# A change to a kernel

A Trainium2 kernel in raw Bass. Each change is traced through the code before it is run; then its result is given, and at the end why.

## The inputs

From the reference program:

~~~python
D_MODEL = 1024
BATCH = 1
SEQ = 1024
DEPTH = 1
DEC_BATCH = 8
DEC_SEQ = 1
PAST_LEN = 8192
PAGE_SIZE = 128
MIX_WIDTH = D_MODEL
SB_WIDTH = MIX_WIDTH // 2
SSM_WIDTH = MIX_WIDTH - SB_WIDTH
SB_HEAD_DIM = 64
SB_HEADS = SB_WIDTH // SB_HEAD_DIM
SB_BIAS_INIT = -8.0
SSM_GROUP = 16
SSM_GROUPS = SSM_WIDTH // SSM_GROUP
SSM_STATE = 64
D_FF = 2816
N_MEM = 256
X_HEADS = 4
X_HEAD_DIM = D_MODEL // X_HEADS
Q_BLOCK = 128
EPS = 1e-6
DT_MIN = 0.001
DT_MAX = 0.1
A_RE_CLIP = -1e-4
kernel_name = 'hymba_stickbreak_s5_macaron_step'
F32 = jnp.float32
~~~

The reference program's inputs, by name, type and shape:

~~~text
x_prompt: float32 [1, 1024, 1024]
x_sample: float32 [8, 1, 1024]
cache_k: float32 [1, 640, 128, 8, 64]
cache_v: float32 [1, 640, 128, 8, 64]
state_ssm_re: float32 [1, 8, 32, 64]
state_ssm_im: float32 [1, 8, 32, 64]
cache_mem_k: float32 [1, 8, 256, 4, 256]
cache_mem_v: float32 [1, 8, 256, 4, 256]
page_table: int32 [8, 64]
mem_prompt: float32 [1, 256, 1024]
g_ffn1: float32 [1, 1024]
w_ffn1_gate: float32 [1, 1024, 2816]
w_ffn1_up: float32 [1, 1024, 2816]
w_ffn1_down: float32 [1, 2816, 1024]
g_mix: float32 [1, 1024]
w_in: float32 [1, 1024, 2048]
sb_bias: float32 [1, 8]
ssm_a_re: float32 [1, 32, 64]
ssm_a_im: float32 [1, 32, 64]
ssm_log_dt: float32 [1, 32]
ssm_b_re: float32 [1, 32, 64, 16]
ssm_b_im: float32 [1, 32, 64, 16]
ssm_c_re: float32 [1, 32, 16, 64]
ssm_c_im: float32 [1, 32, 16, 64]
ssm_d: float32 [1, 512]
w_glu: float32 [1, 512, 512]
b_glu: float32 [1, 512]
g_sb_out: float32 [1, 512]
g_ssm_out: float32 [1, 512]
w_out: float32 [1, 1024, 1024]
g_xattn: float32 [1, 1024]
g_mem: float32 [1, 1024]
w_xq: float32 [1, 1024, 1024]
w_xk: float32 [1, 1024, 1024]
w_xv: float32 [1, 1024, 1024]
w_xo: float32 [1, 1024, 1024]
g_ffn2: float32 [1, 1024]
w_ffn2_gate: float32 [1, 1024, 2816]
w_ffn2_up: float32 [1, 1024, 2816]
w_ffn2_down: float32 [1, 2816, 1024]
g_final: float32 [1024]
~~~

## The kernel

This version passes the check below. Parts that the changes do not touch are left out, as marked.

~~~python
import math
from contextlib import ExitStack
import concourse.bass as bass
from concourse import mybir
from concourse.alu_op_type import AluOpType as ALU
F32 = mybir.dt.float32
F32R = mybir.dt.float32r
I32 = mybir.dt.int32
ACT = mybir.ActivationFunctionType
AX = mybir.AxisListType
ds = bass.ds
P = 128
EPS = 1e-6
KD = 8
NP = 1024
NS = 8
NT = NP + NS
D = 1024
# ... lines 19 to 21 left out
PROMPT_TILES = [(0, 512), (512, 512)]
# ... lines 23 to 26 left out
class Stream:
    def __init__(self, k, name, width=D, more=()):
        self.k, self.width = k, width
        self.slots = [k.raw[:, r] for r in range(RAW_RING)] + list(more)
        self.ring = len(self.slots)
        self.begun = name in k.landed_ahead
        self.landed = list(k.landed_ahead[name]) if self.begun else []
        self.landed += [k.sem(f"{name}_landed{r}") for r in range(len(self.landed), self.ring)]
        self.hi_done = k.sem(f"{name}_hi_done")
        self.lo_done = k.sem(f"{name}_lo_done")
# ... lines 37 to 40 left out
    def load(self, eng, n, c, src, shape=None):
        if self.begun and isinstance(n, int) and n < RAW_RING:
            return
        eng.wait_ge(self.lo_done, n + 1)
        s = self.slot(n, c)
        dst = self.slots[s][:, 0:self.width]
        if shape:
            dst = dst.rearrange("p (k m) -> p k m", k=shape)
        eng.dma_start(dst, src).then_inc(self.landed[s], 16)
# ... lines 50 to 53 left out
    def hi(self, act, n, c, turn, free=None, used=None):
        s = self.slot(n, c)
        act.wait_ge(self.landed[s], 16 * (n // self.ring + 1 if isinstance(n, int) else turn))
        if free is not None:
            act.wait_ge(free, used)
        act.activation(self.k.whi[c % W_RING][:, 0:self.width], self.slots[s][:, 0:self.width], ACT.Copy).then_inc(self.hi_done, 1)
    def lo(self, dve, n, c):
        dve.wait_ge(self.hi_done, n + 1)
        dve.tensor_tensor(self.k.wlo[c % W_RING][:, 0:self.width], self.slots[self.slot(n, c)][:, 0:self.width],
                          self.k.whi[c % W_RING][:, 0:self.width].bitcast(F32), ALU.subtract).then_inc(self.lo_done, 1)
# ... lines 64 to 80 left out
class Late:
    def __init__(self, k, name, tiles, src, gain, hi, lo, square=None, acc=None, root=None, mean=None, banks=(), blocks=KD,
                 first=1):
        self.k, self.tiles, self.src, self.gain, self.blocks, self.first_sums = k, tiles, src, gain, blocks, first
        self.has_root = root is not None
        self.hi_, self.lo_, self.square_, self.acc, self.root, self.mean_, self.banks = hi, lo, square, acc, root, mean, banks
        self.hi_done, self.lo_done, self.squared, self.added, self.summed, self.averaged, self.rooted, self.inverse = (
            k.sem(f"{name}_{s}") for s in ("hi_done", "lo_done", "squared", "added", "summed", "averaged", "rooted", "inverse"))
# ... lines 89 to 91 left out
    def count(self):
        return len(self.tiles) * self.blocks
    def hi(self, act, m):
        t, k, t0, n = self.at(m)
        act.activation(self.hi_[:, k, t0:t0 + n], self.src(k, t0, n), ACT.Copy, scale=self.gain(k)).then_inc(self.hi_done, 1)
    def lo(self, v, m):
        t, k, t0, n = self.at(m)
        v.wait_ge(self.hi_done, m + 1)
        v.scalar_tensor_tensor(out=self.lo_[:, k, t0:t0 + n], in0=self.src(k, t0, n), scalar=self.gain(k),
                               in1=self.hi_[:, k, t0:t0 + n].bitcast(F32), op0=ALU.mult, op1=ALU.subtract).then_inc(self.lo_done, 1)
    def operand(self, pe, t, k):
        pe.wait_ge(self.lo_done, t * self.blocks + k + 1)
    def squares(self, act, t):
        t0, n = self.tiles[t]
# ... lines 106 to 112 left out
    def adds(self, v, t):
# ... lines 114 to 121 left out
    def sums(self, pe, t):
        n = self.tiles[t][1]
        pe.wait_ge(self.added, (t + 1) * (self.blocks - 1))
        if t >= len(self.banks):
            pe.wait_ge(self.averaged, t - len(self.banks) + 1)
        pe.matmul(self.k.ps[self.banks[t % len(self.banks)]][:, 0:n], self.k.ones[:, :], self.acc[:, t, 0:n],
                  start=True, stop=True).then_inc(self.summed, 1)
    def roots(self, act, t):
        t0, n = self.tiles[t]
        act.wait_ge(self.summed, t + 1)
        act.activation(self.mean_[:, t, 0:n], self.k.ps[self.banks[t % len(self.banks)]][:, 0:n], ACT.Copy, scale=1.0 / (self.blocks * P),
                       bias=EPS).then_inc(self.averaged, 1)
        act.wait_ge(self.averaged, t + 1)
        act.activation(self.root[:, t0:t0 + n], self.mean_[:, t, 0:n], ACT.Abs_reciprocal_sqrt).then_inc(self.rooted, 1)
    def invert(self, v, t):
        t0, n = self.tiles[t]
# ... lines 138 to 146 left out
        t0, n = self.tiles[t]
        return self.root[:, t0:t0 + n]
class Final:
# ... lines 150 to 154 left out
    def __init__(self, k, tiles, acc, square):
        self.k, self.tiles, self.acc, self.square = k, tiles, acc, square
        self.flat = acc[:, :, :].rearrange("p t n -> p (t n)")
        self.scaled = k.place("y_T", [P, KD, NT], 0)
        self.rows = k.place("y_rows", [P, 9, D], 32.25)
        self.mean, self.root, self.step = (k.at(f"y_{n}", [P, 9]) for n in ("mean", "root", "step"))
        self.gained, self.squared, self.added, self.summed, self.averaged, self.rooted, self.inverse, self.turned, self.out_act, \
            self.out_dve, self.stored = (k.sem(f"y_{s}") for s in (
# ... lines 163 to 165 left out
    def square_of(self, act, m):
        t, k = divmod(m, KD)
        t0, n = self.tiles[t]
# ... lines 169 to 171 left out
        act.activation(self.square[:, j % 2, 0:n] if k else self.acc[:, t, 0:n], self.k.xT[:, k, t0:t0 + n], ACT.Square).then_inc(self.squared, 1)
    def gain_of(self, act, m):
        t, k = divmod(m, KD)
        t0, n = self.tiles[t]
        act.activation(self.scaled[:, k, t0:t0 + n], self.k.xT[:, k, t0:t0 + n], ACT.Copy,
                       scale=self.k.gains[:, 5, k:k + 1]).then_inc(self.gained, 1)
    def add_of(self, v, m):
# ... lines 179 to 181 left out
        if k:
# ... lines 183 to 185 left out
            v.tensor_tensor(self.acc[:, t, 0:n], self.acc[:, t, 0:n], self.square[:, j % 2, 0:n], ALU.add).then_inc(self.added, 1)
    def sums(self, pe, g):
        b, m, p = self.GROUPS[g]
        pe.wait_ge(self.added, self.TILES_BEFORE[g] * (KD - 1))
        if 0 < g < 3:
            pe.wait_ge(self.averaged, g)
        for j in range(b, b + m):
            i = pe.matmul(self.k.ps[self.SUM_BANK[g]][0:p, j:j + 1], self.flat[:, j * P:j * P + p], self.k.ones[:, 0:1], start=True, stop=True)
        i.then_inc(self.summed, 1)
    def roots(self, act, g):
        b, m, p = self.GROUPS[g]
        act.wait_ge(self.summed, g + 1)
        act.activation(self.mean[0:p, b:b + m], self.k.ps[self.SUM_BANK[g]][0:p, b:b + m], ACT.Copy, scale=1.0 / D, bias=EPS).then_inc(self.averaged, 1)
        act.wait_ge(self.averaged, g + 1)
        act.activation(self.root[0:p, b:b + m], self.mean[0:p, b:b + m], ACT.Abs_reciprocal_sqrt).then_inc(self.rooted, 1)
    def invert(self, v, g):
# ... lines 202 to 210 left out
    def turn(self, pe, b):
        p = self.rows_of(b)
        pe.wait_ge(self.gained, self.TILES_BEFORE[self.GROUP_OF[b]] * KD)
        for half in range(2):
# ... lines 215 to 220 left out
            i.then_inc(self.turned, 1)
    def out_by_act(self, act, b):
        p = self.rows_of(b)
        act.wait_ge(self.turned, 2 * b + 1)
        act.wait_ge(self.inverse, 3 * self.GROUP_OF[b] + 3)
        act.activation(self.rows[0:p, b, 0:512], self.k.ps[2 * b % self.BANKS][0:p, :], ACT.Copy, scale=self.root[0:p, b:b + 1]).then_inc(self.out_act, 1)
    def out_by_dve(self, v, b):
        p = self.rows_of(b)
        v.wait_ge(self.turned, 2 * b + 2)
# ... lines 230 to 240 left out
    def act(self, act):
        self.roots(act, 0)
        self.roots(act, 1)
        for b in range(9):
            self.out_by_act(act, b)
            if b == 3:
                self.roots(act, 2)
                self.roots(act, 3)
    def dve(self, v):
        self.invert(v, 0)
        self.invert(v, 1)
        for b in range(9):
            self.out_by_dve(v, b)
            if b == 3:
                self.invert(v, 2)
                self.invert(v, 3)
    def sp(self, sp):
        o = self.k.o
        for b in range(9):
            sp.wait_ge(self.out_act, b + 1)
            sp.wait_ge(self.out_dve, b + 1)
            dst = o["y_prompt"][b * P:(b + 1) * P, :] if b < 8 else o["y_sample"]
# ... lines 263 to 269 stand in the diff
        self.summed = k.sem(f"{name}_summed")
        self.drained = k.sem(f"{name}_drained")
        assert 6 * len(tiles) % len(banks) == 0 and (count < 12 or count % 6 >= 3)
    def bank(self, c, t):
        return self.banks[(c * len(self.tiles) + t) % len(self.banks)]
# ... lines 275 to 284 left out
    def credits_drain(self, eng):
        eng.sem_inc(self.drained, len(self.banks))
    def act(self, act, drain=None, ahead=True, beside=None):
        T = len(self.tiles)
        def hi(n, c, turn):
            self.w.hi(act, n, c, turn, self.summed, n * T + T)
        def step(n, c, turn):
            self.half = turn - 1
            if drain:
                for t, (t0, size) in enumerate(self.tiles):
                    act.wait_ge(self.summed, n * T + (t + 1 + W_RING * T))
                    drain(n, c, t, t0, size, self.bank(c, t))
            if not isinstance(n, int) or n + 3 < self.count:
                hi(n + 3, (c + 3) % 6, turn + ((c + 3) // 2 - c // 2))
            if beside:
                beside(n)
        if ahead:
            self.act_ahead(act)
        self.units(act, step)
    def weight_at(self, m):
# ... lines 305 to 311 stand in the diff
        for m in range(self.late.count()):
            if (n := self.weight_at(m)) is not None:
                self.w.hi(act, n, n, n // 2 + 1)
            self.late.hi(act, m)
        if self.late.has_root:
            for t in range(len(self.tiles)):
                self.late.squares(act, t)
# ... lines 319 to 325 stand in the diff
        self.w.lo(v, 0, 0)
        later = {self.late.count() - 4: 1, self.late.count() - 1: 2}
        for m in range(self.late.count()):
            self.late.lo(v, m)
            if m in later:
                self.w.lo(v, later[m], later[m])
        if self.late.has_root:
            for t in range(len(self.tiles)):
                self.late.adds(v, t)
    def dve(self, v, drain=None, ahead=True, beside=None):
        T = len(self.tiles)
# ... lines 337 to 343 stand in the diff
            if not isinstance(n, int) or n + 3 < self.count:
                self.w.lo(v, n + 3, (c + 3) % 6)
            if beside:
                beside(n)
        if ahead:
            self.dve_ahead(v)
        self.units(v, step)
    def pe(self, pe, beside=None):
        T = len(self.tiles)
        pe.sem_inc(self.summed, W_RING * T)
        def step(n, c, turn):
            self.w.ready(pe, n)
            for t, (t0, size) in enumerate(self.tiles):
                pe.wait_ge(self.drained, n * T + (t + 1))
# ... lines 358 to 371 stand in the diff
        self.units(pe, step)
class Timetable:
    PER_GROUP = 12
# ... lines 375 to 386 left out
        b, at = divmod(t, self.PERIOD)
# ... lines 388 to 396 left out
        b, at = divmod(t - self.VALUES - (self.PERIOD - 1), self.PERIOD)
# ... lines 398 to 406 left out
class Decode:
# ... lines 408 to 410 left out
    VR = 8
    def __init__(self, k, name):
# ... lines 413 to 438 left out
        self.sums = k.sem(f"{name}_sums")
# ... lines 440 to 446 left out
        self.stored = k.sem(f"{name}_stored")
# ... lines 448 to 463 left out
    def prepare(self, pool):
# ... lines 465 to 469 left out
        for c in range(4):
            rows = self.mask[32 * c:32 * c + 32, :]
# ... lines 472 to 569 left out
    def weigh(self, pe, n):
        b, quad = divmod(n, 16)
# ... lines 572 to 587 left out
class LastKeys:
# ... lines 589 to 594 left out
    def __init__(self, k, q, pages):
        self.k, self.q, self.pages = k, q, pages
        at = lambda name, shape, kb: k.nc.alloc_sbuf_tensor_at(name, shape, F32, offset=k.x_offset + kb * 1024)
        self.kt = at("last_kt", [P, self.KR, self.KC * 512], 0)
        self.z = at("last_z", [P, 512], 16)
        self.keys = k.a["cache_k"].rearrange("g p n -> p g n")
        self.tables_in, self.times_q, self.scored = (k.sem(f"last_{s}") for s in ("tables_in", "times_q", "scored"))
        self.k_in = [k.sem(f"last_k_in{r}") for r in range(self.KR)]
# ... lines 603 to 605 left out
    def load(self, pool, late, prepare):
# ... lines 607 to 632 left out
class LastWeights:
    PAGES = 64
    BANK = 7
    def __init__(self, k, z):
        at = lambda name, shape, kb: k.nc.alloc_sbuf_tensor_at(name, shape, F32, offset=k.x_offset + int(kb * 1024))
        self.k, self.z = k, z
        self.zb, self.e, self.later_sb = (at(f"last_{n}", [P, 512], kb) for n, kb in (("zb", 22), ("e", 24), ("later", 26)))
        self.tri, self.bias = at("last_tri", [P, P], 28), at("last_bias", [P, NS], 28.5)
        self.bias_in, self.consts, self.biased, self.kept, self.softplus_done = (
            k.sem(f"lastw_{s}") for s in ("bias_in", "consts", "biased", "kept", "softplus"))
# ... lines 643 to 669 left out
        self.sums, self.later, self.within, self.logw = (self.k.sem(f"lastw_{s}") for s in ("sums", "later", "within", "logw"))
    def page_sums(self, pe):
        pe.matmul(self.k.ps[self.BANK], self.k.ones[:, :], self.e[:, :], start=True, stop=True).then_inc(self.sums, 1)
    def later_pages(self, v):
        last = 8 * (self.PAGES - 1)
        bank = self.k.ps[self.BANK]
# ... lines 676 to 690 left out
class Values:
    VR = 16
    FIRST = Timetable.WEIGHED_HERE
    COUNT = NS - FIRST
    BANKS = (6, 7)
    def __init__(self, k, vt, w, own, mask, pages):
        self.k, self.vt, self.w, self.own, self.mask, self.pages = k, vt, w, own, mask, pages
        self.values = k.a["cache_v"].rearrange("g p n -> p g n")
        self.v_used, self.own_done, self.columns_done, self.stored, self.exped = (
            k.sem(f"late_v_{s}") for s in ("used", "own_done", "columns", "stored", "exped"))
        self.v_in = [k.sem(f"late_v_in{r}") for r in range(self.VR)]
# ... lines 702 to 704 left out
    OTHERS = range(VR, COUNT * 64)
# ... lines 706 to 709 left out
    def make_mask(pool, mask, made):
        pool.memset(mask[:, :], 1.0).then_inc(made, 1)
        for c in range(4):
            rows = mask[32 * c:32 * c + 32, :]
# ... lines 714 to 719 left out
    def load(self, eng, parity, pages):
        for n in pages[parity::2]:
            if n >= self.VR:
                eng.wait_ge(self.v_used, n // 4 - self.VR // 4 + 1)
            page = eng.value_load(self.pages[0:1, n:n + 1], min_val=0, max_val=639)
            eng.dma_start(self.vt[:, n % self.VR], self.values[:, ds(page, 1), :]).then_inc(self.v_in[n % self.VR], 16)
    def weigh(self, pe, n):
        b, quad = divmod(n, 16)
# ... lines 728 to 751 left out
class Kernel:
    def __init__(self, nc, a, o):
        self.nc, self.a, self.o = nc, a, o
        self.ctx = ExitStack()
        self.cursor = (nc.sbuf_base + 31) // 32 * 32
        self.persistent()
    def sem(self, name):
        return self.nc.alloc_semaphore(name=name)
    def at(self, name, shape, dt=F32):
# ... lines 761 to 775 left out
        self.ident = self.at("ident", [P, P])
        self.ones = self.at("ones", [P, P])
        self.gains = self.at("gains", [P, 7, KD])
        self.b_glu = self.at("b_glu", [P, 4])
        self.osT = self.at("osT", [P, 4, NS])
        self.psum = self.ctx.enter_context(nc.psum_tensor("banks", [P, 8 * 512], F32))
        self.ps = [self.psum[:, b * 512:(b + 1) * 512] for b in range(8)]
        self.arena = self.cursor
        self.ssm_angle, self.ssm_ck, self.ssm_gt, self.ssm_rot, self.ssm_early, self.ssm_states = 13, 60, 66, 210, 18, 46
# ... lines 785 to 795 left out
        self.rows_ahead = self.sem("rows_ahead")
# ... lines 797 to 815 left out
    def samples_ahead(self):
        nc, a, o, ps, place = self.nc, self.a, self.o, self.ps, self.place
# ... lines 818 to 820 left out
        self.hhi = place("a_hhi", [P, KD, NP], 0, F32R)
        self.hlo = place("a_hlo", [P, KD, NP], 32, F32R)
# ... lines 823 to 848 left out
        rows = place("a_rows", [P, 4, P], 62)
# ... lines 850 to 880 left out
        at = {item: n for n, item in enumerate(order)}
# ... lines 882 to 894 left out
        with nc.Block() as block:
# ... lines 896 to 953 left out
            def _(act):
# ... lines 955 to 966 left out
                def take(item, *moves):
                    act.wait_ge(q["turned"], at[item] + 1)
                    for out, in_ in moves:
                        ins = act.activation(out, in_, ACT.Copy)
                    ins.then_inc(q["taken"], 1)
# ... lines 972 to 979 left out
                def squares(tb):
                    act.wait_ge(xp_in[tb % 4], 16 * (tb // 4 + 1))
                    for h in range(2):
                        m = 2 * tb + h
                        if m:
                            act.wait_ge(q["p_squared"], m)
                        act.activation(unused[:, :], xp[:, tb % 4, h * 512:(h + 1) * 512], ACT.Square,
                                       accum_out=ss[:, tb, h:h + 1]).then_inc(q["p_squared"], 1)
# ... lines 988 to 1023 left out
                def hi(m):
                    t, k = divmod(m, KD)
                    act.wait_ge(q["p_scaled"], m + 1)
                    if m == 0:
                        act.wait_ge(q["stored_ck"], 32)
                        act.wait_ge(q["stored_kernels"], 48)
                    act.activation(self.hhi[:, k, t * 512:(t + 1) * 512], scaled[:, m % 2], ACT.Copy).then_inc(q["p_hi"], 1)
# ... lines 1031 to 1247 left out
                def sums(j):
                    pe.wait_ge(q["squared"], j + 1)
                    for k in range(KD):
                        i = mm(SUMS, self.ones[:, :], sq[:, k * NS:(k + 1) * NS], start=k == 0, stop=k == KD - 1)
                    i.then_inc(q["sums"], 1)
# ... lines 1253 to 1363 left out
    def ffn1(self):
        nc, a, ps = self.nc, self.a, self.ps
        self.cursor = self.arena
        name, tiles, gate, up, down = "ffn", PROMPT_TILES, a["w_ffn1_gate"], a["w_ffn1_up"], a["w_ffn1_down"]
        T, N, GROUPS, DOWNS, DR = 2, NP, FF // 256, 2 * KD, 2
        plan = Timetable()
        hhi, hlo = self.hhi, self.hlo
        self.cursor += 2 * 4 * KD * N
        ghi = self.at(f"{name}_ghi", [P, 2, N], F32R)
# ... lines 1373 to 1375 left out
        GATE, UP = (0, 1), (2, 3)
# ... lines 1377 to 1413 left out
                def load(n):
                    if n < len(units):
                        src, parts = weight_unit(n)
                        w.load(sp, n, n % 6, src, parts)
# ... lines 1418 to 1445 left out
                def hi(n):
                    w.hi(act, n, n % 6, n // 2 + 1, *(freed(n) if n >= 3 else (None, None)))
# ... lines 1448 to 1597 left out
                unit_tile("gate", 0, 0, 0)
                unit_tile("gate", 0, 0, 1)
# ... lines 1600 to 1605 left out
                            unit_tile("gate", i + 1, 0, at - 6)
# ... lines 1607 to 1612 left out
    def seven_operands(self, name):
        H, KH = NT // 2, KD // 2
        block = KH * H * 4 / 1024
        where = {"b11": (4, 5), "t2": (6, 7), "t3": (0, 1), "t4": (2, 12), "b21": (3, 8), "t1": (9, 13), "b22": (10, 11)}
        hi = [self.place(f"{name}_{x}_hi", [P, KH, H], block * h, F32R) for x, (h, _) in where.items()]
        lo = [self.place(f"{name}_{x}_lo", [P, KH, H], block * l, F32R) for x, (_, l) in where.items()]
        sums = {x: self.place(f"{name}_{x}", [P, KH, H], block * (16 if x == "t3" else l)) for x, (_, l) in where.items()}
        return hi, lo, [sums[x] for x in where], self.place(f"{name}_acc", [P, 3, 344], 14 * block)
    def seven_ahead(self, proj, gain):
        tiles = ALL_TILES
        H, KH = NT // 2, KD // 2
        B11, T2, T3, T4, _, T1, _ = range(7)
        hi, lo, total, acc = self.seven = self.seven_operands("ffn2")
        b12 = self.place("xo_next_b12", [P, KH, H], 15 * KH * H * 4 / 1024)
        square = self.place("xo_next_square", [P, 3, 344], 14 * KH * H * 4 / 1024 + 4.03125)
# ... lines 1628 to 1631 left out
        def act(eng):
            def beside(n):
# ... lines 1634 to 1647 left out
        def dve(v):
            def beside(n):
# ... lines 1650 to 1678 left out
    def ffn_by_seven(self, name, gate, up, down, gain):
        a, ps = self.a, self.ps
        tiles = ALL_TILES
        T, N = len(tiles), NT
        GROUPS = FF // 256
        TILES_DOWN = KD * T
        H, S, KH = NT // 2, NT // 4, KD // 2
# ... lines 1686 to 1690 left out
        ghi = self.at(f"{name}_ghi", [P, 2, N], F32R)
# ... lines 1692 to 1702 left out
        late = Late(self, f"{name}_n", tiles, None, None, None, None, None, acc, root, mean, [6, 7])
        final = Final(self, tiles, y_acc, y_square)
# ... lines 1705 to 1734 left out
        with self.nc.Block() as block:
# ... lines 1736 to 1749 left out
            def _(act):
# ... lines 1751 to 1789 left out
                def operand(b, src, scale=lambda k: 1.0):
# ... lines 1791 to 1847 left out
            def _(v):
                def low(i, ph, o):
                    n = 7 * ph + o
                    v.wait_ge(w_hi, i * LOS + (n + 1))
                    ins = v.tensor_tensor(half_slot(self.wlo, n), SOURCE[o], half_slot(self.whi, n).bitcast(F32), ALU.subtract)
# ... lines 1853 to 2002 left out
            def _(pe):
# ... lines 2004 to 2023 left out
                def body(i, last):
                    first = is_first(i)
# ... lines 2026 to 2069 left out
    def project_in(self):
# ... lines 2071 to 2074 left out
        hhi = self.at("in_hhi", [P, KD, NP], F32R)
        hlo = self.at("in_hlo", [P, KD, NP], F32R)
        self.cursor = self.after_qkvu - 4 * 4096
        square, acc, mean = (self.at(f"in_{n}", [P, 2, 512]) for n in ("square", "acc", "mean"))
        root = self.place("in_root", [P, NP], 128)
        late = Late(self, "in_n", PROMPT_TILES, lambda k, t0, n: self.xT[:, k, t0:t0 + n],
                    lambda k: self.gains[:, 1, k:k + 1], hhi, hlo, square, acc, root, mean, [6, 7])
# ... lines 2082 to 2085 left out
        with nc.Block() as block:
# ... lines 2087 to 2101 left out
            def _(v):
# ... lines 2103 to 2110 left out
                def beside(n):
# ... lines 2112 to 2120 left out
    def attention(self):
        nc, a, o, ps = self.nc, self.a, self.o, self.ps
        self.cursor = self.after_qkvu
        self.oT = self.at("oT", [P, 4, NT])
# ... lines 2125 to 2134 left out
        self.late_pages = self.place("s_vpages", [1, Values.COUNT * 64], 136.5, I32)
# ... lines 2136 to 2139 left out
        self.late_mask = self.place("s_vmask", [P, 512], 45.5)
# ... lines 2141 to 2147 left out
        S = {n: self.sem(f"at_{n}") for n in names}
# ... lines 2149 to 2168 left out
        with nc.Block() as block:
# ... lines 2170 to 2218 left out
            def _(act):
# ... lines 2220 to 2240 left out
                def take(item):
                    n = number[item]
                    act.wait_ge(S["turned"], n + 1)
                    if item[0] == "rows":
# ... lines 2245 to 2249 left out
                        rows = (ktm, vtm)[which]
# ... lines 2251 to 2294 left out
            def _(pe):
                def scores(s, c):
# ... lines 2297 to 2302 left out
                    for h in range(2):
                        rows = slice(h * 64, h * 64 + 64)
# ... lines 2305 to 2311 left out
                def turn(item):
                    n = number[item]
                    if n >= 2:
# ... lines 2315 to 2317 left out
                        else:
                            pe.wait_ge(S["taken"], sum(x[0] == "turn" for x in items[:n - 1]))
# ... lines 2320 to 2331 left out
                    i.then_inc(S["turned"], 1)
                def values(s):
# ... lines 2334 to 2336 left out
                    if j and qb % 4 == 0:
                        pe.wait_ge(S["out_sb"], 2 * (j - 1) + qb // 4 + 1)
                    if s == 4:
                        pe.wait_ge(last.logw, 1)
                    pe.wait_ge(S["taken"], sum(x[0] == "turn" for x in items[:number[of_step(s)[-1]] + 1]))
# ... lines 2342 to 2364 left out
    def ssm(self):
        nc, a, o, ps = self.nc, self.a, self.o, self.ps
        T, L, C, G = 16, 8, 16, 32
        XW, SW = P + 40, P + 1
        place = self.place
# ... lines 2370 to 2380 left out
        s0 = smalls[:, 304:560].rearrange("p (i b t) -> p i b t", i=2, b=NS)
        X = self.X
        t = [place(f"s_t{i}", [P, T // 2 * P], at) for i, at in enumerate((99, 103, 48, 56))]
# ... lines 2384 to 2400 stand in the diff
                 "split_lo", "gated", "scaled")
        q = {n: self.sem(f"s_{n}") for n in names}
# ... lines 2403 to 2414 stand in the diff
            def _(sp):
                sp.wait_ge(self.late_pages_in, 16)
                late_v.load(sp, 1, late_v.FIRST_PAGES)
                for i in range(2):
# ... lines 2419 to 2425 stand in the diff
                for j, dst in enumerate(("ssm_re_sample", "ssm_im_sample")):
                    sp.dma_start(o[dst].rearrange("b (t x) -> (b t) x", x=P), srows[:, 2 + j]).then_inc(q["ystores"], 16)
                sp.wait_ge(late_v.v_used, 16 * Values.COUNT - 3)
# ... lines 2429 to 2436 stand in the diff
            def _(pool):
                late_v.prepare(pool)
                late_v.load(pool, 0, late_v.OTHERS)
            @block.scalar
            def _(act):
                glu.credits_drain(act)
                def take(kind, i, out, in_, func=ACT.Copy, last=True, **kw):
                    act.wait_ge(q["quad"], number(kind, i) + 1)
                    ins = act.activation(out, in_, func, **kw)
                    if last:
                        ins.then_inc(q["taken"], 1)
                def bank(kind, i):
                    return ps[number(kind, i) % 4]
# ... lines 2450 to 2462 left out
                take("final", 0, srows[:, 2:4].rearrange("p i x -> p (i x)"), bank("final", 0)[:, 2 * P:4 * P])
                for t_ in range(1, 3):
                    self.first_half.squares(act, t_)
                for i in range(EARLY, 8):
                    take_y(i)
# ... lines 2468 to 2473 stand in the diff
                    if i == 6:
                        act.wait_ge(late_v.v_used, 16 * Values.COUNT)
                        for n in range(2):
                            glu.w.hi(act, n, n, 1)
                    take("turn", i, gT[:, :, i:NP:L], bank("turn", i).rearrange("p (k n) -> p k n", k=4))
# ... lines 2479 to 2482 left out
                act.wait_ge(q["taken"], kinds["turn"] + 9)
                act.wait_ge(q["ystores"], 64)
                for t_, (t0, n) in enumerate(ALL_TILES):
# ... lines 2486 to 2498 stand in the diff
                n_v = [0]
                def step(ins):
                    n_v[0] += 1
# ... lines 2502 to 2515 left out
                H = T // 2
# ... lines 2517 to 2519 left out
                for half in range(2):
# ... lines 2521 to 2523 left out
                    v.wait_ge(q["taken"], kinds["gsum"] + (half + 1) * H)
# ... lines 2525 to 2560 left out
                for n in range(2):
                    glu.w.lo(v, n, n)
                for t_, (t0, n) in enumerate(ALL_TILES):
                    v.wait_ge(q["split_hi"], t_ + 1)
                    v.tensor_tensor(glo[:, :, t0:t0 + n], gT[:, :, t0:t0 + n], ghi[:, :, t0:t0 + n].bitcast(F32),
# ... lines 2566 to 2577 stand in the diff
                    n = number(kind, i)
                    if n >= 4:
                        pe.wait_ge(q["taken"], n - 3)
                    return ps[n % 4]
                def done(ins):
                    ins.then_inc(q["quad"], 1)
                mm, turn = pe.matmul, pe.transpose
# ... lines 2585 to 2602 left out
                for kind in ("y", "ysample"):
                    for i in range(8):
                        if kind == "y" and i == EARLY:
                            weigh(1)
                            pe.wait_ge(q["v"], self.ssm_states)
# ... lines 2608 to 2626 left out
                            for j in range(2):
                                ins = mm(out, s[j], ck[j][r, t_, 1:steps + 1].rearrange("p k c -> p (k c)"), start=False, stop=j == 1)
                        done(ins)
                        if kind == "y" and i == 7:
# ... lines 2631 to 2636 stand in the diff
                    b = quad("turn", l)
                    for m in range(4):
                        ins = turn(b[:, m * P:(m + 1) * P], yg[:, l, m * P:(m + 1) * P], self.ident[:, :])
                    done(ins)
                b = quad("turn", 8)
                for m in range(4):
                    ins = turn(b[:, m * NS:(m + 1) * NS], ys[:, m * P:(m + 1) * P], self.ident[0:NS, 0:NS])
                done(ins)
# ... lines 2645 to 2651 stand in the diff
        for n in shape[1:]:
            size *= n
        assert off + size <= (self.ring_end if ring else self.nc.sbuf_usable_end), name
        return self.nc.alloc_sbuf_tensor_at(name, shape, dt, offset=off)
    def memory(self):
# ... lines 2657 to 2673 stand in the diff
                       place("mns_mean", [P, 1, NS], 120.5), [3], blocks=4),
                  Late(self, "mn1", ALL_TILES, lambda k, t0, n: self.ossm[:, k, t0:t0 + n], None, None, None, square,
                       place("mn_acc", [P, 3, 344], 100.25), place("mn_root", [P, NT], 96.125),
                       place("mn_mean", [P, 3, 344], 104.5), [5, 6, 7], blocks=4)]
# ... lines 2678 to 2686 stand in the diff
                proj.sp(sp)
                proj.w.next_stage(sp, 16, "mix")
                sp.wait_ge(self.x_back, 16)
                for j, (name, src) in enumerate((("mem_k_prompt", mk), ("mem_v_prompt", self.mv))):
                    sp.wait_ge(out_sb, 4 * j + 4)
# ... lines 2692 to 2703 stand in the diff
                            act.wait_ge(joined, 1)
                        halves[i].squares(act, t)
                    if n in (5, 6, 7, 8):
# ... lines 2707 to 2709 left out
                for i in range(8):
                    act.wait_ge(turned, i + 1)
                    j, b, half = i // 4, i // 2 % 2, i % 2
                    act.activation((mk, self.mv)[j][:, b, half * 512:(half + 1) * 512], ps[4 + i % 4], ACT.Copy).then_inc(out_sb, 1)
            @block.vector
# ... lines 2715 to 2721 stand in the diff
                def beside(n):
                    if n in (2, 3, 4, 5):
                        i, t = NORMS[n - 2]
                        halves[i].adds(v, t)
                    if n in (7, 8, 9, 10):
# ... lines 2727 to 2730 left out
                        for k in range(4):
                            x = half.src(k, t0, size)
                            v.tensor_tensor(x, x, half.inverse_rms(t), ALU.mult).then_inc(mixed, 1)
# ... lines 2734 to 2746 stand in the diff
                        halves[i].sums(pe, t)
                proj.pe(pe, beside)
                pe.wait_ge(proj.drained, 16 + 3)
                pe.wait_ge(halves[1].averaged, 3)
                for i in range(8):
                    j, b, half = i // 4, i // 2 % 2, i % 2
                    if i >= 4:
                        pe.wait_ge(out_sb, i - 3)
# ... lines 2755 to 2757 left out
                    ins.then_inc(turned, 1)
    def add_product(self, name, weight, hi, lo, next_stage, late=None, after=None, ahead=None):
# ... lines 2760 to 2763 left out
        with nc.Block() as block:
# ... lines 2765 to 2774 left out
            def _(v):
                proj.credits_dve(v)
                proj.credits_drain(v)
                def add(n, c, t, t0, size, bank):
                    x = self.xT[:, ds(n, 1), t0:t0 + size]
                    v.tensor_tensor(x, x, self.ps[bank][:, 0:size].rearrange("p (a n) -> p a n", a=1), ALU.add).then_inc(proj.drained, 1)
# ... lines 2781 to 2784 left out
    def mix(self):
        place = self.place
        hi = place("mix_hi", [P, KD, NT], 0, F32R)
        lo = place("mix_lo", [P, KD, NT], 81, F32R)
        late = Late(self, "mix_n", ALL_TILES, lambda k, t0, n: (self.oT, self.ossm)[k // 4][:, k % 4, t0:t0 + n],
                    lambda k: self.gains[:, 6, k:k + 1], hi, lo)
        self.add_product("mix", "w_out", hi, lo, "xq", late, lambda sp: sp.wait_ge(self.memory_stored, 32))
    def cross_queries(self):
        nc, a, place = self.nc, self.a, self.place
# ... lines 2794 to 2799 left out
        square = place("x_square", [P, 2, 344], 37.25)
        late = Late(self, "x_n", ALL_TILES, lambda k, t0, n: self.xT[:, k, t0:t0 + n],
                    lambda k: self.gains[:, 2, k:k + 1], self.xhi, self.xlo, square, acc, root, mean, [6, 7])
        proj = Project(self, "xq", KD, lambda n, c, half: a["w_xq"].rearrange("(k p) n -> p k n", p=P)[:, :, ds(n * P, P)],
                       self.xhi, self.xlo, ALL_TILES, [0, 1, 2, 3, 4, 5], late=late)
        with nc.Block() as block:
# ... lines 2806 to 2812 left out
            def _(v):
                proj.credits_dve(v)
                proj.credits_drain(v)
                def drain(n, c, t, t0, size, bank):
# ... lines 2817 to 2822 left out
    def cross(self):
        nc, a, ps, place = self.nc, self.a, self.ps, self.place
        GR, HEADS, NM, SCALE = 8, 4, 256, 1.0 / 16
# ... lines 2826 to 2830 left out
        sums = place("c_sums", [P, 2, 4], 44.8)
# ... lines 2832 to 2850 left out
        with nc.Block() as block:
            @block.sync
            def _(sp):
                def load(n):
                    if n >= 4:
                        sp.wait_ge(q["reduced"], n - 3)
                    sp.dma_start(cache[:, n % 4], a["cache_mem_k"][n].rearrange("(b p) n -> p b n", p=P)).then_inc(cache_in[n % 4], 16)
                def load_v(b):
                    sp.dma_start(values[b], a["cache_mem_v"][b].rearrange("(b p) n -> p b n", p=P)).then_inc(v_in[b], 16)
                def query(n):
                    if n >= 2:
                        sp.wait_ge(q["product"], n - 1)
                    sp.dma_start(qb[:, n % 2], self.xq_dram[n:n + 1, :].to_broadcast([P, D])).then_inc(qb_in[n % 2], 16)
# ... lines 2864 to 3088 left out
~~~

## The check

Each version is built for the chip and then run in the instruction-level simulator with its race detector on. The run must end, and the outputs must be finite and agree with the reference within bounds. A version can fail by a data race, a semaphore race, a deadlock, NaN or inf, wrong values, a read of memory that it has not written, or a refusal by the build. The simulator fills memory that was never written with NaN and refuses most reads of bytes that still belong to an earlier tile. The race detector takes semaphore waits and drains, with what follows from them, as order. Queue order serves between TensorE's matmuls and transposes, except in the row-tile case below; on another engine it does not order a compute instruction's write after an earlier compute instruction's read, whatever the distance. It also counts as data races, when nothing orders them, two engines on one PSUM bank and 32-partition quadrant, reads included; two matmuls from different row tiles of one tiling mode into one bank and quadrant; and two Pool instructions in which different Q7 cores both read or both write the same 16 partitions, the cores being counted from each operand's start partition. A wait on an engine's compute instruction covers its earlier compute instructions. Most reads of SBUF or PSUM bytes last written under another tensor's name are refused, padding included.

## Change 1, to the kernel above

~~~diff
--- before.py
+++ after.py
@@ -263,7 +263,8 @@
             sp.dma_start(dst, self.rows[0:self.rows_of(b), b]).then_inc(self.stored, 16)
         sp.wait_ge(self.stored, 16 * 9)
 class Project:
-    def __init__(self, k, name, count, src, hi, lo, tiles, banks, blocks=KD, late=None, more=(), operand=None):
+    def __init__(self, k, name, count, src, hi, lo, tiles, banks, blocks=KD, late=None, more=(), operand=None, prepared=False):
+        self.prepared = prepared
         self.k, self.count, self.src, self.hi_, self.lo_, self.late, self.operand = k, count, src, hi, lo, late, operand
         self.tiles, self.banks, self.blocks = tiles, banks, blocks
         self.w = Stream(k, name, blocks * P, more)
@@ -305,7 +306,7 @@
         at = (0, 6, 12) if self.late.count() > 15 else (0, 3, 6)
         return at.index(m) if m in at else None
     def act_ahead(self, act):
-        if not self.late:
+        if not self.late or self.prepared:
             for n in range(3):
                 self.w.hi(act, n, n, n // 2 + 1)
             return
@@ -319,7 +320,7 @@
             for t in range(len(self.tiles)):
                 self.late.roots(act, t)
     def dve_ahead(self, v):
-        if not self.late:
+        if not self.late or self.prepared:
             for n in range(3):
                 self.w.lo(v, n, n)
             return
@@ -337,7 +338,7 @@
         def step(n, c, turn):
             if drain:
                 for t, (t0, size) in enumerate(self.tiles):
-                    if self.late and self.late.has_root and n == 0:
+                    if self.late and self.late.has_root and not self.prepared and n == 0:
                         self.late.invert(v, t)
                     v.wait_ge(self.summed, n * T + (t + 1 + W_RING * T))
                     drain(n, c, t, t0, size, self.bank(c, t))
@@ -358,14 +359,14 @@
                 if self.operand and n == 0:
                     self.operand(pe, t)
                 for k in range(self.blocks):
-                    if self.late and n == 0:
+                    if self.late and not self.prepared and n == 0:
                         self.late.operand(pe, t, k)
                     i = three_passes(pe, self.k.ps[self.bank(c, t)][:, 0:size],
                                      self.k.whi[c % 3][:, k * P:(k + 1) * P], self.k.wlo[c % 3][:, k * P:(k + 1) * P],
                                      self.hi_[:, k, t0:t0 + size], self.lo_[:, k, t0:t0 + size], k == 0,
                                      k == self.blocks - 1)
                 i.then_inc(self.summed, 1)
-                if self.late and self.late.has_root and n == self.late.first_sums:
+                if self.late and self.late.has_root and not self.prepared and n == self.late.first_sums:
                     self.late.sums(pe, t)
             if beside:
                 beside(n)
@@ -2384,17 +2385,22 @@
         S = [place("s_S0", [P, T, SW], 24), nc.alloc_sbuf_tensor_at("s_S1", [P, T, SW], F32, offset=self.x_offset + 22 * 1024)]
         yg = place("s_yg", [P, L, 512], 0)
         gT = place("s_gT", [P, 4, NT], 16)
-        ghi = place("s_ghi", [P, 4, NT], 33, F32R)
+        ghi = place("s_ghi", [P, 4, NT], 97.25, F32R)
         glo = place("s_glo", [P, 4, NT], 81, F32R)
         self.ossm = place("ossm", [P, 4, NT], 125.5)
-        sig = place("s_sig", [P, 2, 344], 50)
+        sig = place("s_sig", [P, 2, 344], 113.5)
         self.first_half = Late(self, "mn0", [(0, 344), (344, 344), (688, 336)], lambda k, t0, n: self.oT[:, k, t0:t0 + n], None, None,
                                None, place("s_nsquare", [P, 3, 344], 111.1875), place("s_nacc", [P, 3, 344], 107.125),
                                place("s_nroot", [P, NT], 99), place("s_nmean", [P, 3, 344], 103.0625), [4, 5], blocks=4)
-        self.m_rows = place("m_rows", [P, 2, D], 0)
+        self.m_rows = place("m_rows", [P, 2, D], 32.125)
+        mT = place("m_T", [P, KD, 256], 48.125)
+        self.m_hi, self.m_lo = place("m_hhi", [P, KD, 256], 32.125, F32R), place("m_hlo", [P, KD, 256], 40.125, F32R)
+        self.m_late = m_late = Late(self, "m_n", [(0, 256)], lambda k, t0, n: mT[:, k, t0:t0 + n], lambda k: self.gains[:, 3, k:k + 1],
+                                    self.m_hi, self.m_lo, place("m_square", [P, 2, 256], 116.5), place("m_acc", [P, 1, 256], 118.5),
+                                    place("m_root", [P, 256], 60.5), place("m_mean", [P, 1, 256], 119.5), [6])
         vw = self.late_weights
         late_v = Values(self, place("s_vt", [P, Values.VR, 512], 0, ring=True), vw,
-                        place("s_vown", [P, Values.COUNT, 512], 56), self.late_mask, self.late_pages)
+                        place("s_vown", [P, Values.COUNT, 512], 56.25), self.late_mask, self.late_pages)
         glu = Project(self, "glu", 4, lambda n, c, half: a["w_glu"].rearrange("(k p) n -> p k n", p=P)[:, :, n * P:(n + 1) * P],
                       ghi, glo, ALL_TILES, [0, 1, 2, 3, 4, 5], blocks=4, operand=lambda pe, t: pe.wait_ge(q["split_lo"], t + 1))
         names = ("ck_in", "toep_in", "quad", "taken", "v", "ystores", "split_hi",
@@ -2403,12 +2409,14 @@
         groups_of = lambda i: slice(i // 2 * 8 + i % 2, i // 2 * 8 + 8, 2)
         quads, kinds = 0, {}
         EARLY = 4
-        for kind, n in (("gsum", 16), ("y_early", EARLY), ("final", 1), ("y_late", 8 - EARLY), ("ysample", 8), ("turn", 9)):
+        for kind, n in (("gsum", 16), ("y_early", EARLY), ("final", 1), ("y_late", 8 - EARLY), ("ysample", 4), ("memory", 4), ("ysample_late", 4), ("turn", 9)):
             kinds[kind] = quads
             quads += n
         def number(kind, i):
             if kind == "y":
                 return kinds["y_early"] + i if i < EARLY else kinds["y_late"] + i - EARLY
+            if kind == "ysample" and i >= 4:
+                return kinds["ysample_late"] + i - 4
             return kinds[kind] + i
         with nc.Block() as block:
             @block.sync
@@ -2419,7 +2427,10 @@
                     sp.dma_start(ck[i][:, :, :, :].rearrange("p t k c -> p (t k c)"), self.ck_dram[i]).then_inc(q["ck_in"], 16)
                 sp.wait_ge(self.toep_kept, 16 * L)
                 sp.dma_start(toep[:, :, :].rearrange("p g n -> p (g n)"), self.toep_dram).then_inc(q["toep_in"], 16)
-                late_v.load(sp, 1, late_v.OTHERS)
+                late_v.load(sp, 1, late_v.OTHERS[0:64])
+                sp.wait_ge(q["v"], self.ssm_states)
+                sp.dma_start(self.m_rows[:, :, :], a["mem_prompt"].rearrange("(b p) n -> p b n", p=P)).then_inc(self.rows_ahead, 16)
+                late_v.load(sp, 1, late_v.OTHERS[64:])
                 sp.wait_ge(q["taken"], kinds["final"] + 1)
                 for j, dst in enumerate(("ssm_re_prompt", "ssm_im_prompt")):
                     sp.dma_start(o[dst].rearrange("g p -> (g p)").rearrange("(r x) -> r x", x=P), srows[0:T, j]).then_inc(q["ystores"], 16)
@@ -2429,8 +2440,6 @@
                 glu.sp(sp)
                 sp.wait_ge(q["taken"], kinds["turn"])
                 sp.dma_start(self.xT[:, :, :].rearrange("p k n -> p (k n)"), self.x_dram).then_inc(self.x_back, 16)
-                sp.wait_ge(q["taken"], kinds["turn"] + 9)
-                sp.dma_start(self.m_rows[:, :, :], a["mem_prompt"].rearrange("(b p) n -> p b n", p=P)).then_inc(self.rows_ahead, 16)
                 glu.w.next_stage(sp, 4, "m")
                 sp.wait_ge(q["ystores"], 64)
             @block.gpsimd
@@ -2468,6 +2477,9 @@
                 for t_ in range(3):
                     self.first_half.roots(act, t_)
                 for i in range(8):
+                    if i == 4:
+                        for j in range(4):
+                            take("memory", j, mT[:, 2 * j:2 * j + 2].rearrange("p k n -> p (k n)"), bank("memory", j))
                     take("ysample", i, ys[:, :].rearrange("p (g c) -> p g c", c=C)[:, groups_of(i)],
                          bank("ysample", i)[0:NS].rearrange("p (g n) -> p g n", g=4)[:, :, 0:C], ACT.Gelu_apprx_tanh)
                 for i in range(8):
@@ -2486,13 +2498,20 @@
                     act.activation(ghi[:, :, t0:t0 + n], gT[:, :, t0:t0 + n], ACT.Copy).then_inc(q["split_hi"], 1)
                     if t_ == 0:
                         glu.w.hi(act, 2, 2, 2)
+                for m in range(KD):
+                    m_late.hi(act, m)
+                def beside_sigmoids(n):
+                    if n == 0:
+                        m_late.squares(act, 0)
+                    if n == 2:
+                        m_late.roots(act, 0)
                 def gate(n, c, tt, t0, size, bank_):
                     m = n * 3 + tt
                     if m >= 2:
                         act.wait_ge(q["gated"], m - 1)
                     act.activation(sig[:, m % 2, 0:size], ps[bank_][:, 0:size], ACT.Sigmoid,
                                    bias=self.b_glu[:, n:n + 1]).then_inc(glu.drained, 1)
-                glu.act(act, gate, ahead=False)
+                glu.act(act, gate, ahead=False, beside=beside_sigmoids)
             @block.vector
             def _(v):
                 glu.credits_dve(v)
@@ -2566,12 +2585,21 @@
                                     ALU.subtract).then_inc(q["split_lo"], 1)
                     if t_ == 0:
                         glu.w.lo(v, 2, 2)
+                v.wait_ge(q["ystores"], 64)
+                v.wait_ge(q["taken"], kinds["turn"] + 9)
+                def beside_gate(n):
+                    if n == 0:
+                        for m in range(KD):
+                            m_late.lo(v, m)
+                        m_late.adds(v, 0)
+                    if n == 2:
+                        m_late.invert(v, 0)
                 def gated(n, c, tt_, t0, size, bank_):
                     m = n * 3 + tt_
                     v.wait_ge(glu.drained, 6 + m + 1)
                     v.tensor_tensor(self.ossm[:, n, t0:t0 + size], sig[:, m % 2, 0:size], gT[:, n, t0:t0 + size],
                                     ALU.mult).then_inc(q["gated"], 1)
-                glu.dve(v, gated, ahead=False)
+                glu.dve(v, gated, ahead=False, beside=beside_gate)
             @block.tensor
             def _(pe):
                 def quad(kind, i):
@@ -2631,6 +2659,13 @@
                             for t_ in range(3):
                                 self.first_half.sums(pe, t_)
                         weigh(2 if kind == "y" and i < EARLY else 1)
+                        if kind == "ysample" and i == 3:
+                            pe.wait_ge(self.rows_ahead, 16)
+                            for j in range(4):
+                                b = quad("memory", j)
+                                for m in range(4):
+                                    ins = turn(b[:, m * P:(m + 1) * P], self.m_rows[:, m % 2, (2 * j + m // 2) * P:(2 * j + m // 2 + 1) * P], self.ident[:, :])
+                                done(ins)
                 pe.wait_ge(q["taken"], kinds["turn"])
                 for l in range(8):
                     weigh(1)
@@ -2645,7 +2680,11 @@
                 for b in range(Values.COUNT):
                     late_v.columns(pe, b)
                 pe.wait_ge(q["taken"], kinds["turn"] + 9)
-                glu.pe(pe)
+                def sums_of_memory(n):
+                    if n == 2:
+                        pe.wait_ge(late_v.stored, Values.COUNT)
+                        m_late.sums(pe, 0)
+                glu.pe(pe, sums_of_memory)
     def place(self, name, shape, kb, dt=F32, ring=False):
         off = (self.ring_start if ring else self.arena) + int(kb * 1024) // 32 * 32
         size = 4
@@ -2657,17 +2696,11 @@
         nc, a, o, ps = self.nc, self.a, self.o, self.ps
         NM = 256
         place = self.place
-        rows = self.m_rows
-        mT = place("m_T", [P, KD, NM], 8)
-        hhi = place("m_hhi", [P, KD, NM], 16, F32R)
-        hlo = place("m_hlo", [P, KD, NM], 24, F32R)
+        hhi, hlo, late = self.m_hi, self.m_lo, self.m_late
         self.mkT = place("mkT", [P, KD, NM], 48)
-        mvT = place("m_vT", [P, KD, NM], 32)
-        mk = place("m_k", [P, 2, D], 40)
+        mvT = place("m_vT", [P, KD, NM], 16)
+        mk = place("m_k", [P, 2, D], 24)
         self.mv = place("mv", [P, 2, D], 56)
-        late = Late(self, "m_n", [(0, NM)], lambda k, t0, n: mT[:, k, t0:t0 + n], lambda k: self.gains[:, 3, k:k + 1], hhi, hlo,
-                    place("m_square", [P, 2, NM], 81), place("m_acc", [P, 1, NM], 83), place("m_root", [P, NM], 84),
-                    place("m_mean", [P, 1, NM], 85), [4], first=0)
         square = place("mn_square", [P, 8, 344], 109)
         halves = [Late(self, "mns", [(NP, NS)], lambda k, t0, n: self.oT[:, k, t0:t0 + n], None, None, None,
                        place("mns_square", [P, 4, NS], 120), place("mns_acc", [P, 1, NS], 120.25), place("mns_root", [P, NT], 92),
@@ -2678,9 +2711,8 @@
         NORMS = [(1, 0), (1, 1), (1, 2), (0, 0)]
         view = lambda n: a[n].rearrange("(k p) n -> p k n", p=P)
         proj = Project(self, "m", 16, lambda n, c, half: view(("w_xk", "w_xv")[c % 2])[:, :, ds(half * P, P)],
-                       hhi, hlo, [(0, NM)], [0, 1, 2], late=late, more=[place(f"m_raw{i}", [P, D], 64 + 0 * i)[:, :] for i in range(0)] + [place(f"m_raw{i}", [P, D], at)[:, :] for i, at in enumerate((121, 86.5))])
-        mT_ps, mT_sb, turned, out_sb, joined, mixed = (
-            self.sem(f"m_{n}") for n in ("T_ps", "T_sb", "turned", "out_sb", "joined", "mixed"))
+                       hhi, hlo, [(0, NM)], [0, 1, 2], late=late, prepared=True, more=[place(f"m_raw{i}", [P, D], 64 + 0 * i)[:, :] for i in range(0)] + [place(f"m_raw{i}", [P, D], at)[:, :] for i, at in enumerate((121, 86.5))])
+        turned, out_sb, joined, mixed = (self.sem(f"m_{n}") for n in ("turned", "out_sb", "joined", "mixed"))
         with nc.Block() as block:
             @block.sync
             def _(sp):
@@ -2692,12 +2724,9 @@
                     sp.dma_start(o[name].rearrange("(b p) n -> p b n", p=P), src[:, :, :]).then_inc(self.memory_stored, 16)
             @block.scalar
             def _(act):
-                act.activation(self.oT[:, :, NP:NT], self.osT[:, :, :], ACT.Copy).then_inc(joined, 1)
-                for i in range(4):
-                    act.wait_ge(mT_ps, i + 1)
-                    act.activation(mT[:, 2 * i:2 * i + 2].rearrange("p k n -> p (k n)"), ps[4 + i], ACT.Copy).then_inc(mT_sb, 1)
-                act.wait_ge(mT_sb, 4)
                 def beside(n):
+                    if n == 0:
+                        act.activation(self.oT[:, :, NP:NT], self.osT[:, :, :], ACT.Copy).then_inc(joined, 1)
                     if n in (1, 2, 3, 4):
                         i, t = NORMS[n - 1]
                         if i == 0:
@@ -2715,7 +2744,6 @@
             def _(v):
                 proj.credits_dve(v)
                 proj.credits_drain(v)
-                v.wait_ge(mT_sb, 4)
                 def drain(n, c, t, t0, size, bank):
                     dst = (self.mkT, mvT)[n % 2]
                     v.tensor_tensor(dst[:, n // 2, :], ps[bank][:, 0:size], late.inverse_rms(0), ALU.mult).then_inc(proj.drained, 1)
@@ -2734,13 +2762,6 @@
                 proj.dve(v, drain, beside=beside)
             @block.tensor
             def _(pe):
-                pe.wait_ge(self.rows_ahead, 16)
-                for i in range(4):
-                    for m in range(4):
-                        k, b = 2 * i + m // 2, m % 2
-                        j = pe.transpose(ps[4 + i][:, m * P:(m + 1) * P], rows[:, b, k * P:(k + 1) * P], self.ident[:, :])
-                    j.then_inc(mT_ps, 1)
-                pe.wait_ge(mT_sb, 4)
                 def beside(n):
                     if n in (5, 6, 7, 8):
                         i, t = NORMS[n - 5]
~~~

### Trace

1. Hunks in order.
- `Project.__init__`: new `prepared`. `act_ahead`/`dve_ahead` take the plain branch, and `late.invert`, `late.operand` and `late.sums` are skipped when it is set.
- ssm placement: `s_ghi` 33→97.25, `s_sig` 50→113.5, `m_rows` 0→32.125; new `m_T` 48.125, `m_hhi` 32.125, `m_hlo` 40.125, `m_square` 116.5, `m_acc` 118.5, `m_mean` 119.5, `m_root` 60.5, with sums in bank 6; `s_vown` 56→56.25.
- Quads: `ysample` 4, `memory` 4, `ysample_late` 4; `number` adapted.
- SP: `OTHERS` cut at 64, the `m_rows` load between the parts, the old load removed.
- ScalarE: four memory takes, `m_late.hi`, then squares and roots beside glu.
- VectorE: two waits, then lo, adds and invert beside glu.
- TensorE: 16 transposes in four quads; `m_late.sums` at n == 2.
- `memory()`: `m_vT` 16, `m_k` 24, `prepared=True`; transposes and their semaphores removed, `joined` copy moved to n == 0.

2. Quad numbering. Starts: gsum 0, y_early 16, final 20, y_late 21, ysample 25, memory 29, ysample_late 33, turn 37. TensorE issues ysample 3 (28), memory 29..32, ysample 4 (33). ScalarE takes memory at i == 4 before ysample 4, the same order. Quad 29 uses bank 1 and waits taken >= 26; quad 32 uses bank 0 and waits taken >= 29. Each take adds one. Turn 8 is number 45, so `kinds["turn"] + 9` = 46 counts every take. Counts close.

3. Transpose layout. Quad j, m=0..3: block `m % 2`, feature block `2*j + m//2`, column m*128. The take writes mT[:, 2j:2j+2] as (k n) with n = block*128 + row. This equals the removed code. The operands are fp32 with an fp32 identity into PSUM, which is legal.

4. Pages. `OTHERS` is range(16,128). `OTHERS[0:64]` is 16..79 and its odd half 17..79; `OTHERS[64:]` gives 81..127. No page is lost or doubled. Page 79 waits v_used >= 79//4 - 4 + 1 = 16. Does the new wait on `q["v"]` close a cycle? TensorE waits for states at y 4. Printed weighs are 8 + 1 up to there, then 4 in late y, 8 in ysample, 8 in turn, 29 in total; left-out lines ask for 8 more before y. At y 4 17 have been asked for, needing pages below 68, all in the first part. At ysample 3 25 quads are used, pages through 99, partly in the second part, which comes behind the states wait that TensorE has passed at y 4. The rows load has no later TensorE dependency, so `rows_ahead` reaches 16. No deadlock.

5. Rows destination 32.125..40.125 KB. S0 takes 16*129*4 = 8256 bytes from 24, ending at 32.0625. gT takes 16512 bytes, ending at 32.125. Neither overlaps. Could it hit a buffer that the y matmuls still read, such as `toep`? Its placement is left out. The load follows the page 79 wait, v_used >= 16, which is the weigh after y 3. So TensorE's reads for y 0 to 3 precede; those for y 4 to 7 need not. What the later y and ysample read there cannot be seen.

6. mT, 48.125..56.125: t[2] covers 48..52, used for states, and TensorE has waited for states. `s_vown` at 56.25 is above it. With the last weights' COUNT of about 2 (32 quads), vown ends at 60.25 and m_root occupies 60.5..61.5. Whatever lies at 60..60.25 is left out. t[3] at 56..60 is older.

7. m_hi overwrites m_rows. ScalarE took all memory quads, each after `quad`, so the transposes have finished reading. ScalarE reading its own mT needs a wait: `act.wait_ge(q["taken"], kinds["turn"] + 9)` precedes `m_late.hi`. VectorE reads mT after the same added wait, and m_hi after `hi_done`. m_rows bytes are fully rewritten under m_hhi before TensorE reads them. The ordering closes.

8. m_lo, 40.125..48.125, covers `s_vmask` at 45.5..47.5. m_lo is written in VectorE's n == 0 beside, after `summed` from glu. TensorE starts glu only after `late_v.columns`, which follows the own blocks that use the mask. This closes unless a hidden reader exists.

9. ghi, 97.25..113.375, now covers s_nroot (99..103.03), s_nmean, s_nacc and part of s_nsquare. ScalarE has itself waited through sums and roots, which covers nsquare. nacc, nmean and nroot are also used by VectorE after that, in lines left out. Does ScalarE wait for that before ghi tile 0? The printed waits are `taken` and `ystores`; `glu.w.hi(act, 2, ...)` comes after tile 0. Four ScalarE lines before are left out, so no wait can be named. The old ghi (33..49.125) lay over s_vmask, whose use against PSUM sums must be by VectorE, since ScalarE takes only per-partition scales and Pool cannot read PSUM by the Trainium skill's PSUM page. The old ghi tile 0 with k=3 (45.09..46.44) touched it, so the passing version needed some order after VectorE's last masked block. That order probably covers the earlier scaling too. This stays open, though likely closed.

10. sig, 113.5..116.19, overlaps nsquare up to 115.22. Its first write follows glu matmuls, which follow `split_lo` on VectorE after the adds. Ordered. m_square 116.5..118.5, acc to 119.5 and mean to 120.5 are disjoint from ghi, sig and ossm (125.5).

11. Interplay in glu. ScalarE n=0: three gates, hi(3), squares. VectorE n=0: three gated, lo(3), eight lo, adds. Squares with ring 2 wait only on adds, and adds on squares; lo waits on finished hi. TensorE n=2 needs drained up to 9 = 6 credits + 3 from n=0, then `added` >= 7 and `stored`. ScalarE n=2 drains, then roots waits summed 1; VectorE n=2 then inverts. No edge runs back, so no deadlock. The second sum bank is 6, outside glu's 0..5, and `late_v.stored` guards the earlier use of it.

12. `memory()`. m_hi/m_lo lie at 32.125..48.125; mvT 16..24 and mk 24..32 lie below. mkT at 48..56 overwrites dead mT. mv at 56..64 covers m_root at 60.5; mv is written after `turned`, and TensorE waits `proj.drained, 16 + 3` first, so all 16 drains have read m_root. mn_square 109..119.75 and mns_* at 120 overlap only dead m_square, m_acc and m_mean. The raws at 121 and 86.5 avoid m_hi and m_lo.

13. `prepared` branch: hi(0..2) and lo(0..2) in order, no wait on late semaphores. `inverse_rms(0)` reads the root inverted in the previous block. The `joined` copy at n == 0 precedes its wait at n == 4. The removed `mT_sb` waits go with the removed copies.

14. Weighing. No counted semaphore or deadlock fault was found. The riskiest access is ghi over s_nroot against VectorE's scaling, whose closing line is left out but is implied by the old ghi lying over the mask. Next come the unseen tenants of 32..48 and 60..60.25. The forecast is a pass, with a data race as the alternative.

Verdict before the run: it passes the check (chance of passing: 70 in 100).

### Result

The version failed with a data race.

~~~text
RaceCondition: Single-core race (core 0)
READ(m_hlo_25655) without proper synchronization with prior op WRITE(mkT_28964) which is DVE instruction #1545, but this READ is only synchronized with DVE instructions through #1543.
Prior Instruction I-29127 : DVE TensorTensor wait:S[m_summed]>=4 out=[dt.float32@mkT_28964_set:[[2048, 128], [1, 256]]] in=[dt.float32@banks_set:[[4096, 128], [1, 256]], dt.float32@m_root_25658_set:[[256, 128], [1, 256]]] op=AluOpType.mult  update:S[m_drained]++1
Current Instruction I-29313 :  PE Matmult out=[dt.float32@banks_set+512:[[4096, 128], [1, 256]]] in=[dt.float32r@m_hlo_25655_set+1792:[[2048, 128], [1, 256]], dt.float32r@whi1_52_set+896:[[1024, 128], [1, 128]]] start_tensor_calc=False stop_tensor_calc=False tile_size=(128, 128) tile_position=(0, 0) 
~~~

## Trying a fix

The message pairs a VectorE write of `mkT` (#1545, `m_summed` >= 4, the drain of n == 0 after three credits) with a TensorE read of `m_hlo` at +1792, block k == 7 of n == 1 into bank 1. The change puts `m_hlo` at 40.125; its 8 KB end at 48.125 KB, while `mkT` starts at 48. The last 128 bytes of k == 7 are shared. Step 12 wrongly treats only mT as overwritten. All 16 products need the low half, so a wait cannot help: the drain would destroy it. `m_lo` needs 8 KB free through `memory()`. Lowering the pair reaches `gT`, and raising `mkT` reaches `mv`. Bytes 0..8 KB held `yg`, dead after the turns; the passing version loaded `m_rows` there then.

~~~diff
--- before.py
+++ after.py
@@ -2395,5 +2395,5 @@
         self.m_rows = place("m_rows", [P, 2, D], 32.125)
         mT = place("m_T", [P, KD, 256], 48.125)
-        self.m_hi, self.m_lo = place("m_hhi", [P, KD, 256], 32.125, F32R), place("m_hlo", [P, KD, 256], 40.125, F32R)
+        self.m_hi, self.m_lo = place("m_hhi", [P, KD, 256], 32.125, F32R), place("m_hlo", [P, KD, 256], 0, F32R)
         self.m_late = m_late = Late(self, "m_n", [(0, 256)], lambda k, t0, n: mT[:, k, t0:t0 + n], lambda k: self.gains[:, 3, k:k + 1],
                                     self.m_hi, self.m_lo, place("m_square", [P, 2, 256], 116.5), place("m_acc", [P, 1, 256], 118.5),
~~~

`m_hlo` at 0..8 KB lies clear of `mvT` (16), `mk` (24), `m_hhi` (32.125) and `mkT` (48). VectorE writes it only after `taken` reaches `kinds["turn"] + 9`, which covers the transposes that read `yg` and the earlier ScalarE writes. The move also clears `s_vmask`. What remains is a left-out tenant of 0..8 KB, unlikely since `m_rows` used it, or a second fault in the rest of `memory()` that the first one hid. Chance of passing: 86 in 100.

The patched version failed with a data race.

~~~text
RaceCondition: Single-core race (core 0)
WRITE(mix_hi_29753) without proper synchronization with prior op READ(m_k_28966) that updates memory_stored to 16, but this WRITE only waited on memory_stored >= 0. The prior op is SDMA packets on HWDGE queue of SP (qSPDynamicHW) engines 0,1,2,3,4,5,6,7,8,9,10,11,12,13,14,15 (#796 on engine 0).
Prior Instruction I-29015 :  SP DMACopy wait:S[m_out_sb]>=4 out=[dt.float32@out_mem_k_prompt_dram_set:[[1024, 128], [131072, 2], [1, 1024]]] in=[dt.float32@m_k_28966_set:[[2048, 128], [1024, 2], [1, 1024]]] queue=qSPDynamicHW mode=Copy oob_is_err=True cce_op=AluOpType.bypass single_packet=False ant_dge_precooked=True  update:S[memory_stored]+=16
[cut]
~~~

### A second try, on top of the first

The first fault is gone: the run passes the `mkT`/`m_hlo` pair, and another race that it hid shows. The message, cut after the prior instruction, names a write of `mix_hi` and the SP DMA that stores `m_k` and raises `memory_stored` to 16; the writer has waited only for `memory_stored` >= 0. The change moved `mk` from 40 to 24, so it fills 24..32 KB. `mix_hi` covers 0..32.25 KB, and in `mix()` the printed wait for `memory_stored`, 32, is the SP's. The SP does not wait for the stores at their issue, so they can run on into the next stage. Either `mix_hi`'s writer must be ordered after that store, or `mk` must lie clear of it. Restoring 40 suffices: `m_hlo` has left those bytes. `mv`, the other stored tile, lies at 56..64, clear already.

~~~diff
--- before.py
+++ after.py
@@ -2700,5 +2700,5 @@
         self.mkT = place("mkT", [P, KD, NM], 48)
         mvT = place("m_vT", [P, KD, NM], 16)
-        mk = place("m_k", [P, 2, D], 24)
+        mk = place("m_k", [P, 2, D], 40)
         self.mv = place("mv", [P, 2, D], 56)
         square = place("mn_square", [P, 8, 344], 109)
~~~

At 40..48 KB `mk` clears `mix_hi`, `mix_lo` (from 81) and `mkT` (from 48), its place in the passing version. It shares 128 bytes with `m_hhi`, which ends at 40.125, but ScalarE writes `mk` only after `turned`, and TensorE raises that after `proj.drained, 16 + 3`, when every product has read `m_hhi`. `mvT` and `m_hlo` are read only by TensorE before `turned`. A third hidden fault in later stages remains possible. Chance of passing: 88 in 100.

The patched version passed the check.

The run confirms both moves together; the patched version was not run on a chip. It cures both faults by address, with no added order. It gives up the change's move of `mk`, which returns to its old place; the load of the memory rows, their transposes, the split and the norm stay in the earlier block. `mk` still shares 128 bytes with `m_hhi`, ordered through `turned`. That only TensorE reads `mvT` rests on left-out lines.

## Why change 1 failed

By the check's rule, a read of bytes that another engine writes needs a wait, or what follows from one, between the two. For `m_hlo` no such order would serve, since later products still need the bytes that the drain of n == 0 overwrites. Before the change distance protected the low parts: the old `m_hlo` ended at 32, below `mkT` at 48. The overlap harms a chip too, as the code's addresses show.

The second fault falls under the rule for DMAs: by the Trainium skill's DMA page, a transfer is known to be over only when its completion semaphore has its full count. A wait in SP's queue does not by itself hold back another engine's writes. Before the change `mk` at 40..48 lay clear of `mix_hi`, so no wait was needed there.

The trace in hindsight. Step 12 went wrong twice where the messages point. It wrote that m_hi and m_lo lie at "32.125..48.125" and in the same step "mkT at 48..56 overwrites dead mT". Only `mvT`, `mk` and the raw slots were compared with m_hi and m_lo; `mkT` was compared with `mT` alone. The unchanged line `self.mkT = place("mkT", [P, KD, NM], 48)`, set against the shift of 0.125, would have shown it.

It also passed "mk 24..32" as lying below m_hi, without looking at the next stage. `hi = place("mix_hi", [P, KD, NT], 0, F32R)` and the store that still reads `mk` would have shown the second fault.

The same step said that `mn_square` at 109..119.75, with the `mns_` buffers, overlaps only `m_square`, `m_acc` and `m_mean`. It also overlaps the moved `s_ghi` (to 113.375) and `s_sig` (113.5..116.19), which neither message concerns.

Step 8 compared m_lo with the mask only. Step 9 left `ghi` over `s_nroot` open; the patched version keeps that placement, so the simulator did not object to it. The quad and `drained` counts in steps 2 and 12 hold on recount; the page ranges and the page 79 wait in step 4 hold for a `COUNT` of 2, which rests on a left-out line.

To carry over. When buffers are moved, compute each end in bytes, above all at an offset with a small fraction such as .125, and compare the whole range with every buffer written while these bytes are still read, by a DMA store too, including unchanged `place` lines of later stages. An overlap is sound only if the last read is ordered before the first write.
